# A change to a kernel

A Trainium2 kernel in raw Bass. Each change is traced through the code before it is run; then its result is given, and at the end why.

## The inputs

From the reference program:

~~~python
D_MODEL = 1024
BATCH = 1
SEQ = 256
DEPTH = 4
CHUNK = 64
QBLOCK = 128
ROPE_THETA = 10000.0
EPS = 1e-6
N_MIXERS = 3
N_A = (DEPTH + 2) // 3
N_B = (DEPTH + 1) // 3
N_C = DEPTH // 3
A_WIDTH = D_MODEL
CONV_WIDTH = 3
B_HEADS = 16
B_HEAD_DIM = 64
B_WIDTH = B_HEADS * B_HEAD_DIM
IDX_HEADS = 8
IDX_DIM = 64
IDX_ROPE_DIM = 32
TOPK_MAX = 256
B_IN_COLS = 4 * B_WIDTH + IDX_HEADS * IDX_DIM + IDX_DIM + IDX_HEADS
C_HEADS = 16
C_Q_LORA = 384
C_KV_LORA = 256
C_NOPE = 64
C_ROPE = 32
C_V = 64
C_QK = C_NOPE + C_ROPE
C_WIDTH = C_HEADS * C_V
C_IN_COLS = C_Q_LORA + C_KV_LORA + C_ROPE + C_WIDTH
DEPTH_2 = 2
N_MIXERS_2 = 2
EXPAND = 2
D_INNER = EXPAND * D_MODEL
POOL_WINDOWS = (2, 4, 8, 16)
N_POOL_GROUPS = len(POOL_WINDOWS)
POOL_GROUP_DIM = D_INNER // N_POOL_GROUPS
SB_HEADS = 16
SB_QK_DIM = 64
SB_V_DIM = D_INNER // SB_HEADS
SB_QK_WIDTH = SB_HEADS * SB_QK_DIM
Q_BLOCK = 128
RMS_EPS = 1e-6
N_POOL_LAYERS = (DEPTH_2 + 1) // 2
N_SB_LAYERS = DEPTH_2 // 2
def setup_inputs(seed=0):
    out = dict(first_inputs(seed))
    for name, value in second_inputs(seed + 1).items():
        if name != "x":
            out[name + "_2"] = value
    return out
def setup_inputs(seed=0):
    import zlib
    import numpy as np
    out = dict(_drawn_inputs(seed))
    spreads = {}
    factors = {'b_norm': 2.781,
     'b_q_norm': 8.0,
     'b_k_norm': 8.0,
     'c_norm': 8.0,
     'c_q_lat_norm': 8.0,
     'c_kv_lat_norm': 8.0,
     'c_q_norm': 8.0,
     'c_k_norm': 8.0,
     'norm_g_2': 4.042,
     'pool_scale_2': 7.192,
     'norm_f_2': 2.712}
    for name, (base, spread) in spreads.items():
        noise = np.random.default_rng([zlib.crc32(name.encode()), seed]).standard_normal(out[name].shape)
        drawn = base * np.exp(spread * noise) if base else spread * noise
        out[name] = __import__('jax').numpy.asarray(drawn.astype(out[name].dtype))
    for name, factor in factors.items():
        out[name] = (out[name] * factor).astype(out[name].dtype)
    return out
~~~

## The kernel

This version passes the check below. Parts that the changes do not touch are left out, as marked.

~~~python
from contextlib import ExitStack
import numpy as np
import concourse.bass as bass
from concourse import mybir
F32 = mybir.dt.float32
F32R = mybir.dt.float32r
I32 = mybir.dt.int32
ACT = mybir.ActivationFunctionType
ALU = mybir.AluOpType
ds = bass.ds
P = 128
D = 1024
T = 256
NK = D // P
NT = T // P
SLOT = 4096
EPS = 1e-6
NEG = -1.0e30
HIDDEN = -1.0e38
TAKEN = -3.0e38
TOPK = 64
HEADS = 16
W384 = 384
# ... lines 24 to 26 left out
A0, B0, C0, A1, P0, S0, END = 0, 10, 22, 32, 42, 58, 74
# ... lines 28 to 48 left out
        self.eng, self.sem, self.n, self.reg, self.per = eng, sem, 0, None, 0
# ... lines 50 to 59 left out
def build(nc, a, out):
    ctx = ExitStack()
    with ctx:
# ... lines 63 to 65 left out
        def put(name, shape, dt=F32):
# ... lines 67 to 70 left out
        raw = [put(f"raw{i}", [P, SLOT]) for i in range(2)]
        whi = [put(f"whi{i}", [P, SLOT], F32R) for i in range(2)]
        wlo = [put(f"wlo{i}", [P, SLOT], F32R) for i in range(2)]
        xT = put("xT", [P, NK, T])
        xh_at = base[0]
        xh, xl = put("xh", [P, NK, T], F32R), put("xl", [P, NK, T], F32R)
# ... lines 77 to 97 left out
        score = at("score", [P, W384], F32, arena_at + 37 * tile_bytes)
# ... lines 99 to 124 left out
        pick = put("pick", [P, W384])
        r = put("r", [P, T])
        r2 = put("r2", [P, T])
        rT = put("rT", [P, 8])
# ... lines 129 to 141 left out
        acc = ctx.enter_context(nc.psum_tensor("acc", [P, 4, 512], F32))
        aux = ctx.enter_context(nc.psum_tensor("aux", [P, 4, 512], F32))
        sems = {}
        def sem(name):
            if name not in sems:
                sems[name] = ctx.enter_context(nc.semaphore(name))
            return sems[name]
        landed = [sem("landed0"), sem("landed1")]
        hi_ready, lo_ready = sem("hi_ready"), sem("lo_ready")
        unit_done = sem("unit_done")
# ... lines 152 to 176 left out
        def q_signal(e):
            return (("q_psum", 1), ("q_psum", 2), ("q_psum", 3), ("unit_done", C0 + 5),
                    ("q_psum", 4), ("unit_done", C0 + 6), ("q_psum", 5), ("unit_done", C0 + 7))[e]
        def k_square(e):
            return arena[:, 44 + e % 4, :]
        def turn_bank(i):
            if i < 12:
                return (aux[:, 0, :], aux[:, 1, :], acc[:, 2, :], acc[:, 3, :])[i % 4]
            return (acc[:, 1, :], acc[:, 2, :], acc[:, 3, :], acc[:, 1, :])[i - 12]
        def turn_out(i):
            t = 16 + 2 * i if i < 8 else 2 * (i - 8)
            return arena[0:96, t:t + 2, :], (G_CK if i < 8 else G_CQ)
        def heads96(bank):
            return bank[0:96, :].rearrange("p (n t) -> p n t", n=2)
# ... lines 191 to 197 stand in the diff
            return (acc[:, t, 0:512], acc[:, 2 + t, 0:T], aux[:, 2 + t, 0:T])[piece]
        FINAL = (slice(0, 512), slice(512, 768), slice(768, 1024))
        def aux_tile(n):
            return aux[:, n // 2, (n % 2) * T:(n % 2) * T + T]
# ... lines 202 to 226 left out
        def free_slot(eng, u):
            eng.wait_ge(lo_ready, 2 * u - 2)
        @block.sync
        def _(sp):
            def load(u, pieces):
                if u >= 2:
                    free_slot(sp, u)
                for dst, src in pieces:
                    sp.dma_start(dst, src).then_inc(landed[u % 2], 16)
# ... lines 236 to 247 left out
            def conv_layer(u0, j):
# ... lines 249 to 257 left out
                def step(b, f, guard):
                    dst = slot(b, 8, 512)
                    if guard is not None:
                        sp.wait_ge(lo_ready, guard)
                    for s in range(4):
                        sp.dma_start(dst[:, :, s * P:s * P + P], src[s][:, :, ds(f * P, P)])\
                            .then_inc(landed[b], 16)
# ... lines 265 to 315 left out
            sp.wait_ge(unit_done, S0 + 12)
# ... lines 317 to 323 left out
        def _(act):
# ... lines 325 to 347 left out
            def first_quarter(u, q):
                c = slice(1024 * q, 1024 * q + 1024)
                act.wait_ge(sem(f"first_in{q}" if u == 0 else f"second_in{q}"), 32)
                A(whi[u][:, c], raw[u][:, c], ACT.Copy).then_inc(sem("first_hi") if q % 2 == 0 else hi_ready, 1)
            def split_half(b, lo, hi, third=False):
                A(whi[b][:, lo:hi], (raw_third if third else raw[b])[:, lo:hi], ACT.Copy).then_inc(hi_ready, 1)
            def split_quarter(u, q):
                if q == 0:
                    act.wait_ge(landed[u % 2], 64 * (u // 2))
                    act.wait_ge(unit_done, u - 1)
                c = half_cut(u)[1] // 4
                ins = A(whi[u % 2][:, c * q:c * q + c], raw[u % 2][:, c * q:c * q + c], ACT.Copy)
                if q % 2:
                    ins.then_inc(hi_ready, 1)
            def split(u, part=(0, 1)):
                cut, end = half_cut(u)
                if 0 in part:
                    act.wait_ge(landed[u % 2], 64 * (u // 2))
                    if u >= 2:
                        act.wait_ge(unit_done, u - 1)
                    split_half(u % 2, 0, cut)
                if 1 in part:
                    split_half(u % 2, cut, end)
# ... lines 371 to 382 left out
            def root(m, log=False):
                act.wait_ge(sem("ms_ready"), m + 1)
                if log:
                    me.link(A(rT[:, 2:4], rT[:, 0:2], ACT.Ln))
                    A(rT[:, 4:6], rT[:, 2:4], ACT.Exp, scale=-0.5).then_inc(sem("sd_ready"), 1)
                    return
                A(rT[:, 2:4], rT[:, 0:2], ACT.Sqrt).then_inc(sem("sd_ready"), 1)
            def y_high(count, dst, src):
                act.wait_ge(sem("y_ready"), count)
                A(dst, src, ACT.Copy).then_inc(sem("yh_ready"), 1)
            y_count = [0]
            def conv_layer(u0, m):
                cgS, zr, sz, yA = (arena[:, n, :] for n in (10, 12, 14, 17))
                def step(b, i, j, u):
                    act.wait_ge(unit_done, u + 1)
                    A(cgS, acc_tile(b, 1), ACT.Copy).then_inc(sem("cg_ready"), 1)
                    act.wait_ge(landed[b], i * 64 + 64 * (u0 // 2 + 1))
# ... lines 400 to 405 left out
                    A(yh[:, ds(j, 1), :], yA, ACT.Copy).then_inc(sem("yh_ready"), 1)
# ... lines 407 to 417 left out
                first_quarter(1, q)
            act.wait_ge(sem("angle_ready"), 2)
            for s in range(2):
                A(trig[:, s, :, :], work[:, 2 + s, 0:96].rearrange("p (t c) -> p t c", t=NT), ACT.Sin)\
# ... lines 422 to 431 stand in the diff
                    if j >= 4:
                        act.wait_ge(sem("turned"), j - 3)
                    A(raw_slot(j), acc[:, 2 * (TOKEN_UNITS[e] % 2) + j % 2, :], ACT.Copy, scale=rT[:, 4 + j % 2:5 + j % 2])\
                        .then_inc(sem("tok_raw"), 1)
            def token_squares(e):
                for j in (2 * e, 2 * e + 1):
                    act.wait_ge(sem("tok_raw"), j + 1)
                    if j >= 4:
                        act.wait_ge(sem("square_used"), j - 3)
                    A(square_slot(j), raw_slot(j), ACT.Square).then_inc(sem("tok_square"), 1)
            def token_out(e):
                for j in (2 * e, 2 * e + 1):
                    act.wait_ge(sem("turned"), j + 1)
                    t0, t = TOKEN_TILES[e], j % 2
                    A(arena[:, t0:t0 + 4, t * P:t * P + P], turned_bank(j).rearrange("p (n t) -> p n t", n=4), ACT.Copy)\
                        .then_inc(sem("tok_out"), 1)
            def half_root(g):
# ... lines 449 to 458 stand in the diff
            act.wait_ge(sem("ki_row"), 1)
            for t in range(NT):
                A(kis[:, t, 0:64], acc[:, 3, 72 * t:72 * t + 64], ACT.Copy, scale=rT[:, 4 + t:5 + t])
# ... lines 462 to 506 stand in the diff
            def softmax_heads(layer):
                h0 = HEADS * layer
                y_count[0] += 8
                for j in range(HEADS // 2 + 1):
                    for i in (2 * j, 2 * j + 1):
                        if i < HEADS:
                            L, st = logit_buf(i)
                            act.wait_ge(sem("logits"), h0 + i + 1)
                            A(L[:, 0:P], L[:, 0:P], ACT.Exp, bias=st[:, 0:1], scale=nf[:, i:i + 1], accum_out=st[:, 2:3])\
                                .then_inc(sem("exp_ready"), 1)
                            A(L[:, P:W384], L[:, P:W384], ACT.Exp, bias=st[:, 1:2],
                              scale=nf[:, HEADS + i:HEADS + i + 1], accum_out=st[:, 3:4]).then_inc(sem("exp_ready"), 1)
# ... lines 519 to 526 stand in the diff
                        turn_copy(12 + 2 * j)
                    if j:
                        for h in (2 * j - 2, 2 * j - 1):
                            act.wait_ge(sem("pt_psum"), h0 + h + 1)
                            if h >= 2:
                                act.wait_ge(sem("pv_done"), h0 + h - 1)
                            A(work[:, 2 + h % 2, :], aux[:, 2 + h % 2, 0:W384], ACT.Copy)\
                                .then_inc(sem("pt_ready"), 1)
                    for u, q in (SPARSE_SPLITS, MLA_SPLITS)[layer].get(j, ()):
# ... lines 536 to 546 left out
            def turn_copy(i):
                act.wait_ge(sem("head_turned"), i + 1)
                dst, gain = turn_out(i)
                A(dst, heads96(turn_bank(i)), ACT.Copy, scale=G[0:96, gain:gain + 1]).then_inc(sem("turn_out_a"), 1)
# ... lines 551 to 563 left out
            act.wait_ge(unit_done, C0 + 2)
# ... lines 565 to 572 left out
            A(lat[:, 0, 0:336], acc[:, 2, 0:336], ACT.Copy, scale=lfac[:, 2:3]).then_inc(sem("lat_a"), 1)
# ... lines 574 to 582 left out
            for c in range(4):
# ... lines 584 to 587 left out
                A(kfull[2 * (c // 2)][:, h:h + 4, 0:64], src[:, :, 0:64], ACT.Copy).then_inc(sem("k_raw_a"), 1)
# ... lines 589 to 600 left out
            for c in range(4):
# ... lines 602 to 605 left out
                A(qraw[2 * g][:, h:h + 4, :], src, ACT.Copy).then_inc(sem("q_out_a"), 1)
# ... lines 607 to 634 left out
            for i, (kind, g) in enumerate(POOL_UNITS):
# ... lines 636 to 646 left out
                if (kind, g) in (("z", 0), ("mix", 0), ("mix", 1), ("mix", 2)):
                    n = g + (kind == "mix")
                    act.wait_ge(sem("pooled"), n + 1)
                    A(ph[:, :, :], pad[2][:, :, 16:16 + T], ACT.Copy).then_inc(sem("ph_ready"), 1)
# ... lines 651 to 698 left out
            act.wait_ge(sem("rt_ready"), 7)
# ... lines 700 to 706 left out
        def _(dve):
            me = Chain(dve, sem("dve_chain"))
            V = nc.vector
            TT, TS, STT = V.tensor_tensor, V.tensor_scalar, V.scalar_tensor_tensor
            def split_half(b, lo, hi, third=False):
                TT(wlo[b][:, lo:hi], (raw_third if third else raw[b])[:, lo:hi], whi[b][:, lo:hi].bitcast(F32),
                   ALU.subtract).then_inc(lo_ready, 1)
            def first_quarter(u, q):
# ... lines 715 to 717 left out
                else:
                    dve.wait_ge(hi_ready, 2 * u + q // 2 + 1)
                TT(wlo[u][:, c], raw[u][:, c], whi[u][:, c].bitcast(F32), ALU.subtract)\
                    .then_inc(sem("first_lo") if q % 2 == 0 else lo_ready, 1)
            def split_quarter(u, q):
                if q % 2 == 0:
                    dve.wait_ge(hi_ready, 2 * u + 1 + q // 2)
# ... lines 725 to 727 left out
                if q % 2:
                    ins.then_inc(lo_ready, 1)
            def split(u, part=(0, 1)):
                cut, end = half_cut(u)
                if 0 in part:
                    dve.wait_ge(hi_ready, 2 * u + 1)
                    split_half(u % 2, 0, cut)
                if 1 in part:
                    dve.wait_ge(hi_ready, 2 * u + 2)
                    split_half(u % 2, cut, end)
            def renorm(m, gain):
                for c in range(5):
                    if c < 4:
# ... lines 741 to 744 left out
                        elif m:
                            dve.wait_ge(unit_done, (A0, B0, C0, A1, P0, S0, END)[m])
# ... lines 747 to 751 left out
                        else:
                            TT(dst, src, dst, ALU.add).then_inc(sem("x_ready"), 1)
                    if c and gain is not None:
                        dve.wait_ge(sem("x_ready"), 4 * m + c)
                        for n in (2 * c - 2, 2 * c - 1):
                            dve.wait_ge(sem("xh_ready"), 8 * m + n + 1)
                            STT(xl[:, n, :], xT[:, n, :], G[:, gain + n:gain + n + 1], xh[:, n, :].bitcast(F32),
                                ALU.mult, ALU.subtract).then_inc(sem("xl_ready"), 1)
                    if m == 0 and c:
                        first_quarter(0, c - 1)
            def token_squares(m):
                dve.wait_ge(sem("sq_ready"), 2 * m + 2)
                me.link(TT(arena[:, 0:4, :], arena[:, 0:4, :], arena[:, 4:8, :], ALU.add))
                me.link(TT(arena[:, 0:2, :], arena[:, 0:2, :], arena[:, 2:4, :], ALU.add))
                TT(arena[:, 0, :], arena[:, 0, :], arena[:, 1, :], ALU.add).then_inc(sem("sq_sum"), 1)
            def newton(x, ms, t):
                me.link(TT(t, x, x, ALU.mult))
                me.link(STT(t, t, -0.5, ms, ALU.mult, ALU.mult))
                return STT(x, t, 1.5, x, ALU.add, ALU.mult)
            def factor(m, square=False, spread=True, log=False):
                dve.wait_ge(sem("ssq_done"), m + 1)
                TS(rT[:, 0:2], aux[:, 0, 0:2], 1.0 / D, EPS, ALU.mult, ALU.add).then_inc(sem("ms_ready"), 1)
                dve.wait_ge(sem("ms_ready"), m + 1)
                dve.wait_ge(sem("sd_ready"), m + 1)
                if not log:
                    me.link(V.reciprocal(rT[:, 4:6], rT[:, 2:4]))
                newton(rT[:, 4:6], rT[:, 0:2], rT[:, 6:8]).then_inc(sem("rt_ready"), 1)
                if spread:
                    spread_copy(m, square)
# ... lines 781 to 788 left out
            def take(u, t, name, scale=None, s=None, space=acc):
                dve.wait_ge(unit_done, u + 1)
# ... lines 791 to 804 left out
            V.tensor_copy(G[:, 16:G_COLS], aux[:, 2, 16:G_COLS]).then_inc(sem("g_ready"), 1)
            dve.wait_ge(sem("g_ready"), 1)
            factor(0, square=True)
            def conv_layer(u0, j2, k):
# ... lines 809 to 812 left out
                def step(b, j, u):
                    dve.wait_ge(unit_done, u + 1)
# ... lines 815 to 818 left out
                    dve.wait_ge(hi_ready, u * 2 + 5)
# ... lines 820 to 825 left out
                    dve.wait_ge(hi_ready, u * 2 + 6)
# ... lines 827 to 833 left out
                    for b in range(2):
                        step(b, i * 2 + b, i * 2 + (u0 + b))
                me.leave(3)
            conv_layer(A0, 0, 0)
# ... lines 838 to 845 stand in the diff
                    t, n = j % 2, 16 if e == 0 else 32
                    dve.wait_ge(sem("tok_raw"), j + 1)
                    if j >= 2:
                        dve.wait_ge(sem("tok_done"), j - 1)
                    raw, turn = by_head(raw_slot(j)), by_head(turn_slot(j))
                    sin = idx_tab[:, 1, t, :] if e == 0 else qk_tab[:, 1 - e % 2, 1, t, :]
                    TT(turn[:, :, 0:n], raw[:, :, n:2 * n], over_heads(sin[:, 0:n]), ALU.mult)
                    TT(turn[:, :, n:2 * n], raw[:, :, 0:n], over_heads(sin[:, n:2 * n]), ALU.mult)\
                        .then_inc(sem("tok_turn"), 1)
            def token_sums(e):
                for j in (2 * e, 2 * e + 1):
                    c = HEADS * (j % 2) + 8 * (e // 3)
                    dve.wait_ge(sem("tok_square"), j - 1)
                    V.tensor_reduce(hf[:, 0, 1 - e % 2, c:c + 8], by_head(square_slot(j)), mybir.AxisListType.X, ALU.add)\
                        .then_inc(sem("square_used"), 1)
            def half_mean(g):
                dve.wait_ge(sem("square_used"), 4 * g + 4)
                TS(half_heads(0, g), half_heads(0, g), 1 / 64, EPS, ALU.mult, ALU.add).then_inc(sem("hmB_ready"), 1)
            def half_factor(g):
                dve.wait_ge(sem("hrB_ready"), g + 1)
                me.link(newton(half_heads(1, g), half_heads(0, g), half_heads(2, g)))
                q = fqB.rearrange("p (t g h) -> p t g h", t=NT, g=2)[:, :, g, :]
                nq = nf[:, :].rearrange("p (t g h) -> p t g h", t=NT, g=2)[:, :, g, :]
                me.link(TS(q, q, 64 ** -0.5, None, ALU.mult))
                TS(nq, q, -1.0, None, ALU.mult).then_inc(sem("hfB_ready"), 1)
            split(B0 + 2, (1,))
            token_turn(0)
# ... lines 873 to 875 left out
            me.link(TS(wi[:, :, :], wi[:, :, :], float(8 ** -0.5 * 64 ** -0.5), None, ALU.mult))
            TT(ki_b[:, :, 0:16], kis[:, :, 16:32], idx_tab[:, 1, :, 0:16], ALU.mult)
            me.link(TT(ki_b[:, :, 16:32], kis[:, :, 0:16], idx_tab[:, 1, :, 16:32], ALU.mult))
            me.link(TT(kis[:, :, 0:32], kis[:, :, 0:32], idx_tab[:, 0, :, :], ALU.mult))
# ... lines 880 to 891 stand in the diff
                    if h == 0:
                        ins = TS(score[:, lo:hi], src[:, lo:hi], w, None, ALU.mult)
                    else:
                        ins = STT(score[:, lo:hi], src[:, lo:hi], w, score[:, lo:hi], ALU.mult, ALU.add)
                    if t == 0:
                        ins.then_inc(sem("idx_half"), 1)
                    else:
# ... lines 899 to 932 stand in the diff
                dve.wait_ge(sem("pv_done"), n)
                dve.wait_ge(sem("z_ready"), gates)
                dve.wait_ge(sem("yl_ready"), gate_n[0])
                TT(ytmp[:, :], o, arena[:, z0 + t, :], ALU.mult).then_inc(sem("y_ready"), 1)
                gate_n[0] += 1
            gate_n = [8]
            def softmax_heads(layer, bias, z0):
                h0 = HEADS * layer
                splits = (SPARSE_SPLITS, MLA_SPLITS)[layer]
                def minima(i):
                    (L, st), S = logit_buf(i), aux[:, i % 2, :]
# ... lines 944 to 981 left out
            def turn_copy(i):
                dve.wait_ge(sem("head_turned"), i + 1)
                dst, gain = turn_out(i)
                TS(dst, heads96(turn_bank(i)), G[0:96, gain:gain + 1], None, ALU.mult).then_inc(sem("turn_out_v"), 1)
            def latent_low(n):
                gain = G_KVL + n - 3 if n >= 3 else G_QL + n
                STT(yl[:, n, :], aux_tile(n - 3) if n >= 3 else acc_tile(1, n), G[:, gain:gain + 1],
                    yh[:, n, :].bitcast(F32), ALU.mult, ALU.subtract).then_inc(sem("latl_ready"), 1)
            split(C0 + 2, (0,))
            factor(2, spread=False, log=True)
            dve.wait_ge(sem("rt_ready"), 3)
# ... lines 993 to 1000 left out
            TS(lms[:, :], lms[:, :], EPS, None, ALU.add).then_inc(sem("lat_ms"), 1)
# ... lines 1002 to 1011 left out
            TS(lat[:, 1, 0:336], acc[:, 3, 0:336], lfac[:, 3:4], None, ALU.mult).then_inc(sem("lat_v"), 1)
# ... lines 1013 to 1022 left out
            def k_factor(g):
                dve.wait_ge(sem("k_root"), g + 1)
                newton(c_heads(1, 1, g), c_heads(0, 1, g), c_heads(2, 1, g)).then_inc(sem("k_factor"), 1)
# ... lines 1026 to 1057 left out
            for c in range(4):
# ... lines 1059 to 1071 left out
                if c % 2:
                    dve.wait_ge(sem("q_summed"), 4 * g + 4)
                    TS(c_heads(0, 0, g), c_heads(0, 0, g), 1 / 96, EPS, ALU.mult, ALU.add).then_inc(sem("q_ms"), 1)
# ... lines 1075 to 1096 left out
            def pool_y_low(g):
                dve.wait_ge(sem("yh_ready"), 32 + g + 1)
                rows = slice(4 * (g % 2), 4 * (g % 2) + 4)
                hi, lo = (yh, yl) if g < 2 else (y2h, y2l)
                TT(lo[:, rows, :], arena[:, 39:43, :], hi[:, rows, :].bitcast(F32), ALU.subtract)\
                    .then_inc(sem("yl_ready"), 1)
            for i, (kind, g) in enumerate(POOL_UNITS):
                dve.wait_ge(unit_done, P0 + i + 1)
# ... lines 1105 to 1147 left out
            for i in range(HEADS + 3):
                if 1 <= i <= HEADS:
# ... lines 1150 to 1152 left out
                    STT(l, work[:, h % 2, :], 0.0, l, ALU.max, ALU.add).then_inc(sem("sp_ready"), 1)
                if i < HEADS:
# ... lines 1155 to 1157 left out
                    TT(work[:, i % 2, :], aux[:, i % 2, 0:W384], mask[:, :], ALU.add).then_inc(sem("zs_ready"), 1)
# ... lines 1159 to 1192 left out
            STT(rT[:, 0:2], lss[:, 4:6], 1.0 / D, lss[:, 6:8], ALU.mult, ALU.add).then_inc(sem("ms_ready"), 1)
            weighted(2)
            dve.wait_ge(sem("ms_ready"), 7)
            dve.wait_ge(sem("sd_ready"), 7)
            newton(rT[:, 4:6], rT[:, 0:2], rT[:, 6:8]).then_inc(sem("rt_ready"), 1)
            dve.wait_ge(sem("rt_ready"), 7)
# ... lines 1199 to 1203 left out
        def _(pool):
            TT, TS = nc.gpsimd.tensor_tensor, nc.gpsimd.tensor_scalar
# ... lines 1206 to 1241 left out
            def angles(ang, k_, part_, turned):
                for s, quarter in ((0, 0.25), (1, 0.0)):
# ... lines 1244 to 1254 left out
                    TS(w_, w_, -PI_SAFE, PI_SAFE, ALU.max, ALU.min).then_inc(sem("angle_ready"), 1)
            def token_squares(m):
                pool.wait_ge(sem("sq_ready"), 2 * m + 2)
                me.link(TT(arena[:, 0:4, :], arena[:, 0:4, :], arena[:, 4:8, :], ALU.add))
                me.link(TT(arena[:, 0:2, :], arena[:, 0:2, :], arena[:, 2:4, :], ALU.add))
                TT(arena[:, 0, :], arena[:, 0, :], arena[:, 1, :], ALU.add).then_inc(sem("sq_sum"), 1)
# ... lines 1261 to 1267 left out
            TS(gain_b[:, 2:4, :], gain_b[:, 0:2, :], -1.0, None, ALU.mult).then_inc(sem("gain_neg"), 1)
# ... lines 1269 to 1277 left out
            for half in range(2):
                c = slice(16 * half, 16 * half + 16)
                nc.gpsimd.tensor_copy(idx_tab[:, 0, :, c], cosI).then_inc(sem("tab_ready"), 1)
                TS(idx_tab[:, 1, :, c], sinI, 1.0 if half else -1.0, None, ALU.mult).then_inc(sem("tab_ready"), 1)
# ... lines 1282 to 1291 left out
            def token_rope(j):
                e, t = j // 2, j % 2
                pool.wait_ge(sem("tok_turn"), j + 1)
                raw, turn = by_head(raw_slot(j)), by_head(turn_slot(j))
                if e == 0:
                    raw, turn = raw[:, :, 0:32], turn[:, :, 0:32]
# ... lines 1298 to 1312 left out
            def y_parts(hi, lo):
                pool.wait_ge(sem("y_ready"), yl_n[0] + 1)
                nc.gpsimd.tensor_copy(hi, ytmp[:, :]).then_inc(sem("yh_ready"), 1)
# ... lines 1316 to 1336 left out
            for g in range(2):
                for t in range(NT):
# ... lines 1339 to 1344 left out
                    TT(q, q, qturn[:, :, :], ALU.add).then_inc(sem("q_done"), 1)
# ... lines 1346 to 1355 left out
            for g in range(4):
                pool.wait_ge(sem("xb_taken"), 2 * g + 2)
                src = 0
                for n in range(ORDER[g] + 1):
                    w, lo = 2 ** n, 2 ** (n + 1) - 1
# ... lines 1361 to 1367 left out
                TT(pad[2][:, :, mid], pad[src][:, :, mid], pad[0][:, :, mid], ALU.subtract).then_inc(sem("pooled"), 1)
                pool.wait_ge(sem("ph_ready"), g + 1)
                TT(pl[:, :, :], pad[2][:, :, mid], ph[:, :, :].bitcast(F32), ALU.subtract).then_inc(sem("pl_ready"), 1)
# ... lines 1371 to 1374 left out
            for h in range(HEADS):
                hi, lo = (yh[:, h], yl[:, h]) if h < 8 else (ySh[:, h - 8], ySl[h // 4 - 2][:, h % 4])
# ... lines 1377 to 1379 left out
        def _(pe):
# ... lines 1381 to 1389 left out
            def unit(u, tiles, h, l, before=None, k0=0, first=True, part=None):
                K, C = unit_shape(u)
                wh, wl = w_view(u, K, C)
                ka, kn = part or (0, K)
                for k in range(ka, ka + kn):
                    if u < 2 and k % 4 == 0:
                        pe.wait_ge(sem("first_lo"), 2 * u + k // 4 + 1)
                    if u < 2 and k % 4 == 2:
                        pe.wait_ge(lo_ready, 2 * u + k // 4 + 1)
                    if u >= 2 and k == 0:
                        pe.wait_ge(lo_ready, 2 * u + 1)
                    if u >= 2 and k == (K + 1) // 2:
                        pe.wait_ge(lo_ready, 2 * u + 2)
                    if before:
                        before(k)
                    for n, (o, c, m) in enumerate(tiles):
                        ins = three(o, wh[:, k, c:c + m], wl[:, k, c:c + m], h[:, k0 + k, :], l[:, k0 + k, :],
                                    first and k == 0 and n % 2 == 0)
                if ka + kn == K:
                    ins.then_inc(unit_done, 1)
            def in_tiles(s):
                return [(acc_tile(s, n), P * n, P) for n in range(4)]
# ... lines 1412 to 1418 left out
            def square_sums(m):
# ... lines 1420 to 1429 left out
                ins.then_inc(sem("ssq_done"), 1)
# ... lines 1431 to 1435 left out
            def spread(m):
                pe.wait_ge(sem("rt_ready"), m + 1)
# ... lines 1438 to 1440 left out
            def out_unit(u, k0, h, l, wait, first):
                unit(u, [(aux_tile(n), P * n, P) for n in range(NK)], h, l, wait, k0=k0, first=first)
            def last_out_unit(u, k0, h, l, before):
                wh, wl = w_view(u, 4, 1024)
                pe.wait_ge(lo_ready, 2 * u + 2)
# ... lines 1446 to 1452 left out
                ins.then_inc(unit_done, 1)
# ... lines 1454 to 1465 left out
            def transpose_parameters():
# ... lines 1467 to 1469 left out
                nc.tensor.transpose(aux[:, 2, P:P + 18], grow[0:18, 1, :], ident[0:18, 0:18]).then_inc(sem("g_psum"), 1)
# ... lines 1471 to 1473 left out
            def conv_layer(u0, m, k, y0):
                unit(u0, in_tiles(0), xh, xl, x_wait(m))
# ... lines 1476 to 1478 left out
                with pe.Fori(1, 4) as i:
                    for b in range(2):
                        pe.wait_ge(sem("acc_free"), i * 2 + (8 * k + b - 1))
                        for kt in range(8):
                            if kt in (0, 4):
                                pe.wait_ge(lo_ready, i * 4 + (2 * (u0 + b) + 1 + kt // 4))
                            for n in range(4):
                                ins = three(acc_tile(b, n), whv[b][:, kt, P * n:P * n + P],
                                            wlv[b][:, kt, P * n:P * n + P], xh[:, kt, :], xl[:, kt, :],
                                            kt == 0 and n % 2 == 0)
                        ins.then_inc(unit_done, 1)
                out_pair(u0 + 8, y0)
            conv_layer(A0, 0, 0, 0)
            def token_unit(u, before=None, part=(0, 8)):
# ... lines 1493 to 1499 stand in the diff
                    for t in range(NT):
                        tok = slice(t * P, t * P + P)
                        ins = three(acc[:, 2 * (u % 2) + t, 0:c_], xh[:, k, tok], xl[:, k, tok], wh[:, k, :],
                                    wl[:, k, :], k == 0)
                if sum(part) == 8:
                    ins.then_inc(unit_done, 1)
            def turn_tokens(e):
                for j in (2 * e, 2 * e + 1):
# ... lines 1508 to 1514 stand in the diff
            def spread_at(m, at):
                def before(k):
                    if k == at:
                        spread(m)
                return before
            token_unit(B0, x_wait(1))
            square_sums(1)
            unit(B0 + 1, [(acc[0:72, 2, 0:T], 0, 72)], xh, xl)
            def taken(name, count):
                pe.wait_ge(sem(name), count)
            def ki_rows(k):
                if k == 2:
                    spread(1)
                if k == 4:
                    taken("ki_flat", 1)
                    for t in range(NT):
# ... lines 1531 to 1543 stand in the diff
                    taken("ki_out", 1)
                    taken("tok_out", 2)
                if h >= 2:
                    pe.wait_ge(sem("idx_relu"), h - 1)
                t, rows = 32 + h // 2, slice(64 * (h % 2), 64 * (h % 2) + 64)
# ... lines 1549 to 1554 stand in the diff
                        turn_tokens(at[k])
                return before
# ... lines 1557 to 1571 stand in the diff
                    if k in (0, 4):
                        pe.wait_ge(lo_ready, 2 * u + 1 + k // 4)
                    for t in range(NT):
                        tok = slice(t * P, t * P + P)
                        ins = three(acc[:, 2 * s + t, :], xh[:, k, tok], xl[:, k, tok], wh[:, k, :],
                                    wl[:, k, :], k == 0)
                if k0 + kn == 8:
                    ins.then_inc(unit_done, 1)
# ... lines 1580 to 1599 left out
            def attention_out(u, y0, k, half):
                wh, wl = w_view(u, 4, 1024)
                if k % 2 == 0:
                    pe.wait_ge(lo_ready, 2 * u + 1 + k // 2)
# ... lines 1604 to 1608 left out
                if k == 3 and half == 1:
                    ins.then_inc(unit_done, 1)
# ... lines 1611 to 1622 left out
            def turn_heads(i):
                if 4 <= i < 12:
                    taken("turn_out_v" if i % 2 else "turn_out_a", (i - 4) // 2 + 1)
                elif i > 12:
# ... lines 1627 to 1632 left out
                ins.then_inc(sem("head_turned"), 1)
            def paired_heads(layer, q, k, v, filler):
                h0 = HEADS * layer
                for j in range(HEADS // 2 + 2):
# ... lines 1637 to 1644 stand in the diff
                                taken("turn_out_v", 5)
                        for i in (2 * j, 2 * j + 1):
                            mm(aux[:, i % 2, 0:P], q(i)[:, 0:P], k(i)[:, 0:P], True)
                        for i in (2 * j, 2 * j + 1):
                            mm(aux[:, i % 2, P:W384], q(i)[:, P:T], k(i), True).then_inc(sem("s_psum"), 1)
                    if j >= 2:
                        t = j - 2
                        pe.wait_ge(sem("pt_ready"), h0 + 2 * t + 2)
                        if t:
                            pe.wait_ge(sem("y_ready"), 8 + 8 * layer + t)
                        if layer == 0 and t in (0, 4):
                            taken("v_ready", 2 + t // 2)
                        for n, (c, p) in enumerate(((0, slice(0, T)), (P, slice(T, W384)))):
                            for h in (2 * t, 2 * t + 1):
                                o = acc[64 * (h % 2):64 * (h % 2) + 64, 0, T * (t % 2):T * (t % 2) + T]
                                ins = mm(o[:, c:T], v[:, n, 64 * h:64 * h + 64], work[:, 2 + h % 2, p], n == 0)
                                if n:
# ... lines 1662 to 1669 stand in the diff
                            if h >= 2:
                                pe.wait_ge(sem("pt_ready"), h0 + h - 1)
                            for n in range(3):
                                ins = nc.tensor.transpose(aux[:, 2 + h % 2, n * P:n * P + P],
# ... lines 1674 to 1676 left out
            def attention_last_out(u, y0):
# ... lines 1678 to 1680 left out
                pe.wait_ge(lo_ready, 2 * u + 4)
# ... lines 1682 to 1688 left out
                ins.then_inc(unit_done, 1)
# ... lines 1690 to 1709 left out
            token_unit(C0, x_wait(2))
            token_unit(C0 + 1, sums_late)
            unit(C0 + 2, [(aux_tile(4 + n), P * n, P) for n in range(4)], xh, xl, latent_turns)
            def latent_event(e, u, n0, kn, c, width):
                wh, wl = w_view(u, *unit_shape(u))
                tok = slice(e % 2 * P, e % 2 * P + P)
                for k in range(kn):
                    if c == 0 and e % 2 == 0 and k in (0, (kn + 1) // 2):
                        pe.wait_ge(lo_ready, 2 * u + 1 + (k > 0))
# ... lines 1719 to 1771 left out
            unit(S0, in_tiles(0), xh, xl, x_wait(5))
# ... lines 1773 to 1783 left out
            def stick_out(u, kt, half):
                wh, wl = w_view(u, 4, 1024)
                if half == 0 and kt % 2 == 0:
                    pe.wait_ge(lo_ready, 2 * u + 1 + kt // 2)
                h = 4 * (u - S0 - 12) + kt
                pe.wait_ge(sem("yl_ready"), 36 + h + 1)
                hi, lo = (yh[:, h, :], yl[:, h, :]) if h < 8 else (ySh[:, h - 8, :], ySl[h // 4 - 2][:, h % 4, :])
# ... lines 1791 to 1794 left out
                if kt == 3 and half == 1:
                    ins.then_inc(unit_done, 1)
            for i in range(HEADS + 2):
                if i < HEADS and i % 2 == 0:
# ... lines 1799 to 1802 left out
                    for h in (i, i + 1):
                        mm(aux[:, h % 2, T:W384], k(h)[:, P:T], q(h)[:, P:T], True).then_inc(sem("z_psum"), 1)
                if 1 <= i <= HEADS:
# ... lines 1806 to 1812 left out
                    mm(o[:, T:W384], tri, sp[:, T:W384], False).then_inc(sem("c_psum"), 1)
# ... lines 1814 to 1833 left out
                if i >= 2:
                    h = i - 2
                    pe.wait_ge(sem("a_ready"), h + 1)
                    pe.wait_ge(sem("v_ready"), 4 + 2 * (h // 4 + 1))
# ... lines 1838 to 1843 left out
                    mm(o[:, P:T], vS[:, 1, P * h:P * h + P], w[:, T:W384], False).then_inc(sem("sb_pv"), 1)
# ... lines 1845 to 1857 left out
            pe.wait_ge(lo_ready, 2 * u + 2)
            pe.wait_ge(sem("yl_ready"), 52)
            for n in range(NK):
# ... lines 1861 to 1865 left out
                if n == NK - 1:
                    ins.then_inc(unit_done, 1)
# ... lines 1868 to 1893 left out
~~~

## The check

Each version is built for the chip and then run in the instruction-level simulator with its race detector on. The run must end, and the outputs must be finite and agree with the reference within bounds. A version can fail by a data race, a semaphore race, a deadlock, NaN or inf, wrong values, a read of memory that it has not written, or a refusal by the build. The simulator fills memory that was never written with NaN and refuses most reads of bytes that still belong to an earlier tile.

## Change 1, to the kernel above

~~~diff
--- before.py
+++ after.py
@@ -191,7 +191,7 @@
         TOKEN_UNITS = (B0, B0 + 2, B0 + 3, B0 + 4, B0 + 5)
         TOKEN_TILES = (32, 0, 8, 4, 12)
         def turned_bank(j):
-            return aux[:, 2 + j % 2, :] if j < 8 else acc[:, 1, :]
+            return aux[:, 2 + j % 2, :]
         def logit_buf(h):
             return work[:, (0, 1, 4, 5)[h % 4], :], stat[:, h % 4, :]
         def final_bank(piece, t):
@@ -422,10 +422,17 @@
                     .then_inc(sem("trig_ready"), 1)
             root(0)
             conv_layer(A0, 0)
+            nc.scalar.preload_act_table_set("natural_log_exp_and_others")
             renorm(1, G_B)
             split(B0 + 1)
-            root(1)
-            nc.scalar.preload_act_table_set("natural_log_exp_and_others")
+            def first_half(u):
+                act.wait_ge(landed[u % 2], 64 * (u // 2))
+                act.wait_ge(unit_done, u - 1)
+                for q in range(2):
+                    c = slice(1024 * q, 1024 * q + 1024)
+                    A(whi[u % 2][:, c], raw[u % 2][:, c], ACT.Copy).then_inc(hi_ready if q else sem("quarter_hi"), 1)
+            first_half(B0 + 2)
+            root(1, log=True)
             def token_raw(e):
                 act.wait_ge(unit_done, TOKEN_UNITS[e] + 1)
                 for j in (2 * e, 2 * e + 1):
@@ -449,10 +456,9 @@
                 act.wait_ge(sem("hmB_ready"), g + 1)
                 me.link(A(half_heads(1, g), half_heads(0, g), ACT.Ln))
                 A(half_heads(1, g), half_heads(1, g), ACT.Exp, scale=-0.5).then_inc(sem("hrB_ready"), 1)
-            split(B0 + 2, (0,))
+            split(B0 + 2, (1,))
             act.wait_ge(sem("rt_ready"), 2)
             token_raw(0)
-            split(B0 + 2, (1,))
             act.wait_ge(unit_done, B0 + 2)
             A(kif[:, :], acc[0:72, 2, 0:T], ACT.Copy).then_inc(sem("ki_flat"), 1)
             split(B0 + 3, (0,))
@@ -462,45 +468,47 @@
                 A(wi[:, t, :], acc[:, 3, 72 * t + 64:72 * t + 72], ACT.Copy, scale=rT[:, 4 + t:5 + t])\
                     .then_inc(sem("ki_raw"), 1)
             split(B0 + 3, (1,))
-            token_raw(1)
-            split(B0 + 4, (0,))
             act.wait_ge(sem("ki_turned"), 1)
             A(arena[:, 36, :], aux[:, 0, 0:T], ACT.Copy).then_inc(sem("ki_out"), 1)
             token_out(0)
-            token_squares(1)
-            split(B0 + 4, (1,))
-            token_raw(2)
+            token_raw(1)
             for h in range(8):
                 act.wait_ge(sem("idx_s"), h + 1)
                 if h >= 2:
                     act.wait_ge(sem("idx_used"), h - 1)
                 A(relu[h % 2][:, :], aux[:, h % 2, 0:W384], ACT.Relu).then_inc(sem("idx_relu"), 1)
                 if h == 1:
-                    split(B0 + 5, (0,))
-                if h == 3:
-                    token_squares(2)
-                if h == 5:
-                    split(B0 + 5, (1,))
+                    split(B0 + 4, (0,))
+                if h == 2:
+                    token_squares(1)
+                if h == 4:
+                    split(B0 + 4, (1,))
+            token_raw(2)
+            split(B0 + 5, (0,))
+            token_squares(2)
+            token_out(1)
+            split(B0 + 5, (1,))
             half_root(0)
             token_raw(3)
             split(B0 + 6, (0,))
             token_squares(3)
-            token_out(1)
+            token_out(2)
             split(B0 + 6, (1,))
             token_raw(4)
             split(B0 + 7, (0,))
             token_squares(4)
-            token_out(2)
             split(B0 + 7, (1,))
+            token_out(3)
             half_root(1)
-            token_out(3)
-            split(B0 + 8)
+            split(B0 + 8, (0,))
             def values(v, u, n, s):
                 act.wait_ge(unit_done, u + 1)
                 for t in range(NT):
                     A(v[:, t, 512 * n:512 * n + 512], acc[:, 2 * s + t, :], ACT.Copy,
                       scale=rT[:, 4 + t:5 + t]).then_inc(sem("v_ready"), 1)
             values(vB, B0 + 6, 0, 0)
+            split(B0 + 8, (1,))
+            token_out(4)
             def silu(t, n, count):
                 act.wait_ge(sem("z_raw"), count)
                 A(arena[:, t:t + n, :], arena[:, t:t + n, :], ACT.Silu).then_inc(sem("z_ready"), 1)
@@ -519,8 +527,6 @@
                     if layer == 0 and j == 0:
                         silu(24, 4, 1)
                         nc.scalar.preload_act_table_set("natural_log_exp_and_others")
-                    if layer == 0 and j == 1:
-                        token_out(4)
                     if layer == 0 and j == 2:
                         values(vB, B0 + 8, 1, 1)
                     if layer == 1 and j < 2:
@@ -838,8 +844,23 @@
             split(A0 + 10)
             renorm(1, G_B)
             split(B0 + 1)
-            factor(1, spread=False)
-            split(B0 + 2, (0,))
+            def mean_square(m):
+                dve.wait_ge(sem("ssq_done"), m + 1)
+                TS(rT[:, 0:2], aux[:, 0, 0:2], 1.0 / D, EPS, ALU.mult, ALU.add).then_inc(sem("ms_ready"), 1)
+            def first_half(u):
+                for q in range(2):
+                    c = slice(1024 * q, 1024 * q + 1024)
+                    if q == 0:
+                        dve.wait_ge(sem("quarter_hi"), 1)
+                    else:
+                        dve.wait_ge(hi_ready, 2 * u + 1)
+                    TT(wlo[u % 2][:, c], raw[u % 2][:, c], whi[u % 2][:, c].bitcast(F32), ALU.subtract)\
+                        .then_inc(lo_ready if q else sem("quarter_lo"), 1)
+            mean_square(1)
+            first_half(B0 + 2)
+            dve.wait_ge(sem("ms_ready"), 2)
+            dve.wait_ge(sem("sd_ready"), 2)
+            newton(rT[:, 4:6], rT[:, 0:2], rT[:, 6:8]).then_inc(sem("rt_ready"), 1)
             dve.wait_ge(sem("tab_ready"), 12)
             def token_turn(e):
                 for j in (2 * e, 2 * e + 1):
@@ -880,12 +901,8 @@
             me.link(TT(kis[:, :, 0:32], kis[:, :, 0:32], ki_b[:, :, :], ALU.add))
             V.tensor_copy(kis[:, :, 64:P], kis[:, :, 0:64]).then_inc(sem("ki_done"), 1)
             split(B0 + 3, (1,))
-            split(B0 + 4, (0,))
             token_turn(1)
-            split(B0 + 4, (1,))
-            token_sums(1)
-            token_turn(2)
-            for h in range(8):
+            def index_head(h):
                 dve.wait_ge(sem("idx_relu"), h + 1)
                 for t, (lo, hi) in enumerate(((0, P), (P, W384))):
                     w, src = wi[:, t, h:h + 1], relu[h % 2]
@@ -899,34 +916,50 @@
                         ins.then_inc(sem("idx_used"), 1)
                 dve.wait_ge(sem("idx_half"), h + 1)
                 dve.wait_ge(sem("idx_used"), h + 1)
-                if h == 2:
-                    split(B0 + 5, (0,))
-                if h == 4:
-                    token_sums(2)
-                    half_mean(0)
-                if h == 6:
-                    split(B0 + 5, (1,))
-            half_factor(0)
-            def top64(lo, hi):
+            def hide(lo, hi):
                 s = score[:, lo:hi]
                 me.link(STT(s, mask[:, lo:hi], HIDDEN / NEG, s, ALU.mult, ALU.add))
-                for _ in range(TOPK // 8):
+            def take_largest(lo, hi, rounds):
+                s = score[:, lo:hi]
+                for _ in range(rounds):
                     me.link(V.max(top8[:, :], s))
                     me.link(V.match_replace(s, top8[:, :], s, TAKEN))
-                TS(pick[:, lo:hi], s, (HIDDEN + TAKEN) / 2, NEG, ALU.is_gt, ALU.mult).then_inc(sem("picked"), 1)
+            def chosen(lo, hi):
+                TS(pick[:, lo:hi], score[:, lo:hi], (HIDDEN + TAKEN) / 2, NEG, ALU.is_gt, ALU.mult).then_inc(sem("picked"), 1)
+            for h in range(8):
+                index_head(h)
+                if h == 2:
+                    split(B0 + 4, (0,))
+                if h == 4:
+                    token_sums(1)
+                if h == 5:
+                    split(B0 + 4, (1,))
             dve.wait_ge(sem("mask_in"), 16)
-            top64(0, P)
+            hide(0, P)
+            take_largest(0, P, 3)
+            token_turn(2)
+            split(B0 + 5, (0,))
+            token_sums(2)
+            half_mean(0)
+            take_largest(0, P, 2)
+            half_factor(0)
+            split(B0 + 5, (1,))
+            take_largest(0, P, 3)
+            chosen(0, P)
+            token_turn(3)
             split(B0 + 6, (0,))
-            token_turn(3)
             token_sums(3)
             split(B0 + 6, (1,))
-            top64(P, W384)
+            hide(P, W384)
+            take_largest(P, W384, 3)
+            token_turn(4)
             split(B0 + 7, (0,))
-            token_turn(4)
             token_sums(4)
             half_mean(1)
             split(B0 + 7, (1,))
             half_factor(1)
+            take_largest(P, W384, 5)
+            chosen(P, W384)
             split(B0 + 8)
             take(B0 + 7, 24, "z_raw")
             def gate(t, z0, o, n, gates):
@@ -1493,7 +1526,9 @@
                 k_, c_ = unit_shape(u)
                 wh, wl = w_view(u, k_, c_)
                 for k in range(part[0], part[0] + part[1]):
-                    if k in (0, 4):
+                    if u == B0 + 2 and k in (0, 2):
+                        pe.wait_ge(lo_ready if k else sem("quarter_lo"), 2 * u + 1 if k else 1)
+                    elif k in (0, 4):
                         pe.wait_ge(lo_ready, 2 * u + 1 + k // 4)
                     if before:
                         before(k)
@@ -1508,7 +1543,7 @@
                     pe.wait_ge(sem("tok_done"), j + 1)
                     o = turned_bank(j)
                     if j >= 2:
-                        pe.wait_ge(sem("tok_out"), j if j >= 9 else j - 1)
+                        pe.wait_ge(sem("tok_out"), j - 1)
                     for n in range(4):
                         ins = nc.tensor.transpose(o[:, P * n:P * n + P], raw_slot(j)[:, P * n:P * n + P], ident)
                     ins.then_inc(sem("turned"), 1)
@@ -1531,13 +1566,11 @@
                         ins = nc.tensor.transpose(acc[:, 3, 72 * t:72 * t + 72], kif[:, t * P:t * P + P],
                                                   ident[0:72, 0:72])
                     ins.then_inc(sem("ki_row"), 1)
-            def ki_turn(k):
-                if k == 2:
+                if k == 7:
                     taken("ki_done", 1)
                     for t in range(NT):
                         ins = nc.tensor.transpose(aux[:, 0, t * P:t * P + P], kis[:, t, :], ident)
                     ins.then_inc(sem("ki_turned"), 1)
-                if k == 4:
                     turn_tokens(0)
             def index_scores(h):
                 if h == 0:
@@ -1549,6 +1582,14 @@
                 o = aux[:, h % 2, :]
                 mm(o[:, 0:P], arena[rows, t, 0:P], arena[rows, 36, 0:P], True)
                 mm(o[:, P:W384], arena[rows, t, P:T], arena[rows, 36, :], True).then_inc(sem("idx_s"), 1)
+            def index_first(k):
+                if k:
+                    index_scores(k - 1)
+            def index_last(k):
+                if k == 0:
+                    index_scores(7)
+                if k == 3:
+                    turn_tokens(1)
             def turn_at(at):
                 def before(k):
                     if k in at:
@@ -1557,15 +1598,15 @@
             taken("tok_raw", 2)
             token_unit(B0 + 2, ki_rows)
             taken("ki_raw", 2)
-            token_unit(B0 + 3, ki_turn)
+            token_unit(B0 + 3, index_first)
             taken("tok_raw", 4)
-            token_unit(B0 + 4, index_scores)
+            token_unit(B0 + 4, index_last)
             taken("tok_raw", 6)
-            token_unit(B0 + 5, turn_at({2: 1}))
+            token_unit(B0 + 5, turn_at({5: 2}))
             taken("tok_raw", 8)
-            token_unit(B0 + 6, turn_at({4: 2}))
+            token_unit(B0 + 6, turn_at({4: 3}))
             taken("tok_raw", 10)
-            unit(B0 + 7, in_tiles(1), xh, xl, turn_at({4: 3}))
+            unit(B0 + 7, in_tiles(1), xh, xl, turn_at({6: 4}))
             def v_unit(u, s, k0=0, kn=8):
                 wh, wl = w_view(u, 8, 512)
                 for k in range(k0, k0 + kn):
@@ -1637,8 +1678,6 @@
                     if j < HEADS // 2:
                         if j:
                             pe.wait_ge(sem("logits"), h0 + 2 * j)
-                        if layer == 0 and j == 4:
-                            taken("tok_out", 10)
                         if layer == 1:
                             taken("turn_out_v" if j % 2 else "turn_out_a", (8 + j) // 2 + 1)
                             if j == 0:
@@ -1662,8 +1701,7 @@
                                     ins.then_inc(sem("pv_done"), 1)
                     filler(2 * j)
                     if layer == 0 and j == 1:
-                        taken("v_ready", 2)
-                        turn_tokens(4)
+                        taken("tok_out", 10)
                     if 1 <= j <= HEADS // 2:
                         for h in (2 * j - 2, 2 * j - 1):
                             pe.wait_ge(sem("p_ready"), h0 + h + 1)
~~~

### Trace

1. Hunks in diff order.
 - `turned_bank`: j = 8, 9 move from `acc[:, 1]` to `aux[:, 2/3]`.
 - ACT head: table preload moves before `renorm(1, G_B)`; new `first_half(B0+2)` with `quarter_hi`; `root(1, log=True)`.
 - ACT middle: `split(B0+2,(1,))` moves before `token_raw(0)`; token_raw, squares, out and splits reorder around the relu loop; `token_out(4)` moves before softmax.
 - DVE: `mean_square`, `first_half` with `quarter_lo`, and inlined `newton` replace `factor(1)`; `top64` splits into `hide`, `take_largest`, `chosen`; token work interleaves.
 - PE: a quarter wait in `token_unit`; `tok_out` wait becomes `j - 1` throughout; ki turn and `turn_tokens(0)` move to k = 7 of B0+2; index scores move to B0+3 and B0+4 k = 0; turns 1 to 4 move to B0+4 through B0+7; `taken("tok_out", 10)` moves to j = 1, and the `v_ready` wait there goes.

2. Quarter split, u = B0+2 = 12. `split(B0 + 1)` leaves hi_ready and lo_ready at 24. ACT `first_half` gives `quarter_hi` 1, then hi_ready 25; `split(B0+2,(1,))` gives 26. DVE waits quarter_hi 1, then hi_ready 25, and gives quarter_lo 1 and lo_ready 25; its `(1,)` part gives 26. PE waits quarter_lo at k = 0, lo_ready 25 at k = 2, and 26 at k = 4 through the `elif`. The 512-column slice used by the token turns makes one k row 512 elements, so 1024 is two rows and the ranges meet at 2048. Does the early write hit slot 0 while B0 reads it? `act.wait_ge(unit_done, u - 1)` asks 11, which is B0's completion. Closed; each new semaphore has one producer.

3. Can that wait block? ACT stands on B0's completion; PE's `token_unit(B0, x_wait(1))` needs B0's split (`split(A0 + 10)`, the same unit) and renorm, both earlier. DVE's `mean_square(1)` waits ssq_done 2, which PE issues after B0. No cycle.

4. `root(1, log=True)` writes `rT[:, 4:6]` on ACT, where the DVE reciprocal wrote before. Could it overwrite a layer-0 value still read? It follows ms_ready 2, which follows ssq_done 2, and PE issues that after its spread of layer 0. DVE reads after `sd_ready` 2, and `newton` increments rt_ready to 2 once. `me.link` separates Ln from Exp. Removing the reciprocal is right, since Exp with -0.5 already gives the inverse root, then polished. The Trainium skill's activation page puts exp and ln in the one set that is preloaded.

5. B0+2, k = 4: ki_flat 1 gives ki_row. ACT then runs `kis`/`wi` to ki_raw 2; of `unit_done` the split of B0+3 first half ahead of it needs only 12. DVE has run `token_turn(0)` (tok_raw 2). Lines 873 to 875 are left out; they precede ki_done in both orders. Does ki_done need B0+2 to finish? The printed ACT and DVE lines up to it ask at most unit_done 12, while B0+2 gives 13. So PE at k = 7 passes `ki_done`, transposes into aux 0 and runs `turn_tokens(0)`, needing tok_done 2, which the pool owes to tok_turn 2. Closed.

6. B0+3 = 13 writes acc 2 and 3. Readers: `kif` (ki_flat, awaited) and `kis`/`wi` (`taken("ki_raw", 2)`). At k = 1, `index_scores(0)` waits ki_out 1 and tok_out 2; ACT gives both before `token_raw(1)`, whose own need is unit_done 13, already due. At k = 7 head 6 waits idx_relu 5. The ACT relu loop waits idx_used h-1, and DVE reaches head 0 after `token_turn(1)`, fed by tok_raw 4 and tok_done 2. Trips run through.

7. Is head 7 circular? It sits at B0+4 k = 0, after lo_ready 29. DVE makes 29 after `index_head(2)`, and ACT made its hi half at h == 1 (unit_done 13). lo_ready 30 for k = 4 comes after head 5, from ACT's h == 4. `token_sums(1)` at head 4 waits tok_square 2, made at ACT h == 2. Closed. Then k = 3 turns j = 2, 3 with tok_out 1 and 2.

8. ACT after the loop: `token_raw(2)` waits unit_done 14 and turned 1, 2; squares wait square_used 1, 2; `token_out(1)` waits turned 4 (B0+4 k = 3). DVE: `token_turn(2)` waits tok_done 4, `token_sums(2)` tok_square 4, `half_mean(0)` square_used 4; `half_factor(0)` waits hrB 1. `half_root(0)` comes after `split(B0 + 5, (1,))`, which on ACT waits for nothing. DVE then does its own second half, releasing PE k = 4 of B0+5; k = 5 turns j = 4, 5 with tok_out 3, 4. No cycle.

9. Middle: B0+6 k = 4 turns j = 6, 7, needing tok_out 6. ACT `token_out(2)` waits turned 6 from B0+5 k = 5. DVE `token_turn(3)` needs tok_raw 8 and tok_done 6. acc 0 and 1 are protected by `taken("tok_raw", 8)`.

10. Last: B0+7 k = 6 turns j = 8, 9, needing tok_done 10 and tok_out 8. `token_out(3)` waits turned 8 (B0+6 k = 4), and `half_root(1)` waits hmB 2, made after `token_sums(4)` (tok_square 8, from ACT before `token_out(3)`). `half_factor(1)` then runs, and `split(B0 + 8)` follows ACT's two halves; `values(vB, B0+6)` between them needs only unit_done 17. `token_out(4)` waits turned 10. The count ends at tok_out 10. The pool's call order at lines 1298 to 1312 is left out; the DVE feeds it tok_turn in the unchanged order 0 to 9.

11. Bank collisions: the Trainium skill's PSUM page says two engines on one bank and quadrant collide.
 - aux 2/3 at j = 8, 9: the previous reader, `token_out(3)`, is covered by tok_out 7 and 8, as `j - 1` names the same bank's last copy.
 - Softmax transposes in aux 2/3 start at j = 1, after `taken("tok_out", 10)`.
 - aux 0/1 at paired_heads j = 0: the last relu reads precede `token_raw(2)` on ACT, and `taken("tok_raw", 6)` covers them.
 - Removed `v_ready` 2: it protected acc 1, no longer used by the turn; acc 0 remains guarded by `taken("v_ready", 2 + t // 2)` at t = 0.

12. Early q/k reads: heads 0 to 7 use tiles of e = 1, 2, complete by the tok_out 8 wait in `turn_tokens(4)`. Tiles of e = 4 are needed from j = 4, and tok_out 10 is now taken at j = 1.

13. Top-k: `hide` once per range, then rounds 3 + 2 + 3 = 8 and 3 + 5 = 8, equal to `TOPK // 8`. Each step is linked, so `chosen` reads finished data. Work in between does not write `score` or `top8` by name; the aliases of the raw, turn and square slots are left out, and token stages overlapped the index and top-k phases before as well.

14. Weighing: no fault found. The riskiest new access is the turn of j = 8, 9 into aux 2/3 ahead of the softmax transposes, closed by `taken("tok_out", 10)` before them. The remaining risk is in unseen pool lines and slot aliases. The forecast is a pass.

Verdict before the run: it passes the check (chance of passing: 84 in 100).

### Result

The version failed with a data race.

~~~text
RaceCondition: Single-core race (core 0)
READ(pick_110) without proper synchronization with prior op WRITE(pick_110) which is DVE instruction #236, but this READ is only synchronized with DVE instructions through #235.
Prior Instruction I-2303 : DVE TensorScalarPtr wait:S[dve_chain]>=80 out=[dt.float32@pick_110_set+128:[[384, 128], [1, 256]]] in=[dt.float32@score_80_set+128:[[384, 128], [1, 256]], -200000000000000000000000000000000000000, -1000000000000000000000000000000] op0=AluOpType.is_gt reverse0=False op1=AluOpType.mult reverse1=False apply_transpose=False is_tensor_scalar_addr=False is_scalar_tensor_tensor=False is_tensor_tensor_scan=False negate_second_output=False  update:S[picked]++1
Current Instruction I-2313 : DVE TENSOR_TENSOR_REDUCE_ADD_MIN out=[dt.float32@work_117_set+128:[[2304, 128], [1, 256]], dt.float32@stat_116_set+1:[[16, 128], [1, 1]]] in=[dt.float32@aux_set+128:[[2048, 128], [1, 256]], dt.float32@pick_110_set+128:[[384, 128], [1, 256]], 300000000000000000000000000000000000000, -1] isa_opcode=174 verify=True op_name=TENSOR_TENSOR_REDUCE_ADD_MIN rd1_en=True subdim=0 shape=CustomDveShape.TTSS imm2=0.0 row=1 perf_max=0 stateful=False 
~~~

## Trying a fix

The message puts the write of `pick` at DVE instruction #236, I-2303, the `is_gt` TS of `chosen(P, W384)`; the [384, 128], [1, 256] pattern is that range. I-2313, also on DVE, reads it synchronized only through #235. Step 13 covers the inputs of `chosen`, not its output. The TS increments `picked` but is not linked. Before the change, `half_factor(1)` followed `top64(P, W384)`, and its links put waits on later DVE work before the softmax. The change moved `chosen(P, W384)` after `half_factor(1)`, leaving `split(B0 + 8)` and `take`, whose waits do not prove that write finished. The reader is likely in left-out `minima`. A repair can make DVE wait for the second `picked`. `chosen(0, P)` still precedes the links of `hide(P, W384)`.

~~~diff
--- before.py
+++ after.py
@@ -962,4 +962,5 @@
             chosen(P, W384)
             split(B0 + 8)
+            dve.wait_ge(sem("picked"), 2)
             take(B0 + 7, 24, "z_raw")
             def gate(t, z0, o, n, gates):
~~~

The two `chosen` calls give `picked` 1 and 2, both on DVE and both before the wait, so the wait cannot block on another engine and both ranges of `pick` are finished before the softmax. The printed lines show no other producer of `picked`; a left-out one is unlikely. The order of the work is kept. A later race on an unseen slot alias, or one around the moved `token_out(4)`, could still have been hidden, but a pass is likelier. Chance of passing: 86 in 100.

The patched version passed the check.

The pass confirms that waiting for `picked` 2 on DVE orders the write of `pick` before the softmax reduction; the patched version was not run on a chip. The patch cures the fault and keeps the change's new order. It makes `take(B0 + 7, 24, "z_raw")` wait as well, though nothing printed of `take` names `pick`; if its left-out lines do not read it either, the wait could stand right after it. That the reader is in `minima` was a guess at left-out lines.

## Why change 1 failed

The rule comes from the message, and the Trainium skill's Vector page agrees: program order alone does not make a same-engine read-after-write safe. Before the change, `half_mean(1)` also stood after the write; its wait for `square_used` 8, which DVE's own `token_sums(4)` gives, most likely covered the write even ahead of the links of `half_factor(1)`.

On a chip the page measures stale reads only back to back and says one intervening DVE op removes them. The two subtracts of `split(B0 + 8)` stand between, so harm is unlikely; this is not run.

The trace in hindsight. Step 13 stopped short. "Each step is linked, so `chosen` reads finished data" is true of the data that `chosen` reads, but the step never asked who reads `pick` afterwards, or what orders that read.

The printed diff raised the question. `chosen` ends in `.then_inc(sem("picked"), 1)` without a link, no printed line of the failing version waits on `picked`, and the change put that write behind work whose waits used to follow it. The reader's own line is left out, but a mask finished shortly before `softmax_heads` called for that check.

Step 14 then found no fault, ranked the aux 2/3 turn as the riskiest access and left the remaining risk to unseen pool lines and slot aliases, which missed this one.

To carry over. When a change moves a DVE write, or the work between it and a later DVE reader, check that the reader still has a wait that implies the write's completion; work that used to stand between them, linked or waiting on DVE's own semaphores, may have been the only cover.
